# A change to a kernel

A Trainium2 kernel in raw Bass. Each change is traced through the code before it is run; then its result is given, and at the end why.

## The inputs

From the reference program:

~~~python
D_MODEL = 1024
BATCH = 1
SEQ = 256
DEPTH = 2
N_A_LAYERS = DEPTH // 2
N_B_LAYERS = DEPTH - N_A_LAYERS
DIFF_HEADS = 8
DIFF_SUB_DIM = D_MODEL // (2 * DIFF_HEADS)
DIFF_V_DIM = 2 * DIFF_SUB_DIM
SWA_Q_HEADS = 16
SWA_KV_HEADS = 2
SWA_HEAD_DIM = D_MODEL // SWA_Q_HEADS
SWA_GROUP = SWA_Q_HEADS // SWA_KV_HEADS
SWA_KV_WIDTH = SWA_KV_HEADS * SWA_HEAD_DIM
WINDOW = 128
BLOCK = 128
D_FF = 2816
ROPE_THETA = 500000.0
ROT_DIM = SWA_HEAD_DIM // 4
NORM_EPS = 1e-5
kernel_name = "yoco_diffattn_swa_sink_macaron"
_drawn_inputs = setup_inputs
def setup_inputs(seed: int = 0) -> dict:
    key = jax.random.key(seed)
    ks = iter(jax.random.split(key, 40))
    f32 = jnp.float32
    def dense(shape, fan_in):
        return jax.random.normal(next(ks), shape, f32) * (fan_in ** -0.5)
    def gain(shape):
        return 1.0 + 0.02 * jax.random.normal(next(ks), shape, f32)
    def small(shape, s):
        return s * jax.random.normal(next(ks), shape, f32)
    x = jax.random.normal(next(ks), (BATCH, SEQ, D_MODEL), f32)
    offsets = jax.random.randint(next(ks), (BATCH, 1), 0, 4096, dtype=jnp.int32)
    positions = jnp.arange(SEQ, dtype=jnp.int32)[None, :] + offsets
    return {
        "x": x,
        "positions": positions,
        "ln_ffn1": gain((DEPTH, D_MODEL)),
        "ffn1_w_gate": dense((DEPTH, D_MODEL, D_FF), D_MODEL),
        "ffn1_w_up": dense((DEPTH, D_MODEL, D_FF), D_MODEL),
        "ffn1_w_down": dense((DEPTH, D_FF, D_MODEL), D_FF),
        "ln_mix": gain((DEPTH, D_MODEL)),
        "ln_ffn2": gain((DEPTH, D_MODEL)),
        "ffn2_w_gate": dense((DEPTH, D_MODEL, D_FF), D_MODEL),
        "ffn2_w_up": dense((DEPTH, D_MODEL, D_FF), D_MODEL),
        "ffn2_w_down": dense((DEPTH, D_FF, D_MODEL), D_FF),
        "a_w_qkv": dense((N_A_LAYERS, D_MODEL, 3 * D_MODEL), D_MODEL),
        "a_w_o": dense((N_A_LAYERS, D_MODEL, D_MODEL), D_MODEL),
        "a_lambda_q1": small((N_A_LAYERS, DIFF_SUB_DIM), 0.1),
        "a_lambda_k1": small((N_A_LAYERS, DIFF_SUB_DIM), 0.1),
        "a_lambda_q2": small((N_A_LAYERS, DIFF_SUB_DIM), 0.1),
        "a_lambda_k2": small((N_A_LAYERS, DIFF_SUB_DIM), 0.1),
        "a_subln": gain((N_A_LAYERS, DIFF_V_DIM)),
        "b_w_q": dense((N_B_LAYERS, D_MODEL, D_MODEL), D_MODEL),
        "b_b_q": small((N_B_LAYERS, D_MODEL), 0.02),
        "b_sinks": small((N_B_LAYERS, SWA_Q_HEADS), 0.5),
        "b_w_o": dense((N_B_LAYERS, D_MODEL, D_MODEL), D_MODEL),
        "b_b_o": small((N_B_LAYERS, D_MODEL), 0.02),
        "kv_norm": gain((D_MODEL,)),
        "kv_w_k": dense((D_MODEL, SWA_KV_WIDTH), D_MODEL),
        "kv_b_k": small((SWA_KV_WIDTH,), 0.02),
        "kv_w_v": dense((D_MODEL, SWA_KV_WIDTH), D_MODEL),
        "kv_b_v": small((SWA_KV_WIDTH,), 0.02),
        "final_norm": gain((D_MODEL,)),
    }
def setup_inputs(seed=0):
    import zlib
    import numpy as np
    out = dict(_drawn_inputs(seed))
    spreads = {}
    factors = {'ln_ffn1': 4.238,
     'ln_ffn2': 6.343,
     'a_subln': 4.293,
     'b_b_q': 8.0,
     'b_sinks': 28.689,
     'b_b_o': 31.84,
     'kv_norm': 8.0,
     'kv_b_k': 59.708,
     'kv_b_v': 35.688,
     'final_norm': 7.506}
    for name, (base, spread) in spreads.items():
        noise = np.random.default_rng([zlib.crc32(name.encode()), seed]).standard_normal(out[name].shape)
        drawn = base * np.exp(spread * noise) if base else spread * noise
        out[name] = __import__('jax').numpy.asarray(drawn.astype(out[name].dtype))
    for name, factor in factors.items():
        out[name] = (out[name] * factor).astype(out[name].dtype)
    return out
~~~

## The kernel

This version passes the check below. Parts that the changes do not touch are left out, as marked.

~~~python
import math
from contextlib import ExitStack
import numpy as np
import concourse.bass as bass
from concourse import mybir
F32 = mybir.dt.float32
F32R = mybir.dt.float32r
BF16 = mybir.dt.bfloat16
I32 = mybir.dt.int32
ALU = mybir.AluOpType
ACT = mybir.ActivationFunctionType
AX = mybir.AxisListType
P = 128
D = 1024
# ... lines 15 to 17 left out
NPOS = SEQ // P
BANK = 512
# ... lines 20 to 29 left out
HEADS = 8
HD = 64
ROT = 16
KVW = 128
# ... lines 34 to 36 left out
SCALE = HD ** -0.5
MASKED = -3.0e38
U_FFN1_0 = 0
U_QKV = U_FFN1_0 + FFN_UNITS
# ... lines 41 to 50 left out
class Tally:
# ... lines 52 to 55 left out
    def next(self, key):
        self.n[key] = self.n.get(key, 0) + 1
        return self.last(key)
    def last(self, key):
        n = self.n.get(key, 0)
        if self.turn is not None and key in self.per_turn:
            return self.turn * self.per_turn[key] + n
        return n
    def enter(self, turn, per_turn):
        self.turn, self.per_turn, self.before = turn, per_turn, dict(self.n)
    def leave(self, turns):
        for key in set(self.n) | set(self.per_turn):
            grew = self.n.get(key, 0) - self.before.get(key, 0)
# ... lines 69 to 79 left out
def trunk(nc, a, out):
    with ExitStack() as ctx:
        def sb(name, shape, dt=F32):
            return ctx.enter_context(nc.sbuf_tensor(name, shape, dt))
        def sem(name):
            return ctx.enter_context(nc.semaphore(name))
# ... lines 86 to 90 left out
        with nc.sbuf_tensor("att_1", [P, FT * SEQ], F32) as att_1:
# ... lines 92 to 106 left out
        sinks = sb("sinks", [P, 2 * HEADS])
        negsink = sb("negsink", [P, 2 * HEADS])
# ... lines 109 to 113 left out
        inv_freq = sb("inv_freq", [P, ROT // 2])
        ang = sb("ang", [P, NPOS, ROT // 2])
        turns = sb("turns", [P, NPOS, ROT // 2])
        whole = sb("whole", [P, NPOS, ROT // 2])
        half_sin = sb("half_sin", [P, NPOS, ROT // 2])
        cos2 = sb("cos2", [P, NPOS, 2, ROT // 2])
# ... lines 120 to 126 stand in the diff
        ss_part = sb("ss_part", [P, 2])
# ... lines 128 to 134 stand in the diff
        sink_e = sb("sink_e", [P, NPOS, HEADS, 2])
        coef = sb("coef", [P, NPOS, HEADS])
        oss = sb("oss", [P, NPOS, HEADS])
        oms = sb("oms", [P, NPOS, HEADS])
        orstd = sb("orstd", [P, NPOS, HEADS])
        kvb = shared[:, 0:512].rearrange("p (t n) -> p t n", t=NPOS)
# ... lines 141 to 160 left out
        qT = att_2[:, 2 * D:4 * D].rearrange("p (k s) -> p k s", k=HEADS)
        kT_a = [f[:, 4 * D:5 * D].rearrange("p (k s) -> p k s", k=HEADS // 2) for f in (att_1, att_2)]
        pT = att_1[:, 0:2 * D].rearrange("p (r n) -> p r n", r=2)
        kv_xn = h[:, :, :].rearrange("p a n -> p (a n)")
        probs = [silu[:, :, :, :].rearrange("p a b n -> p (a b n)"),
                 h[:, :, :].rearrange("p a n -> p (a n)")]
        bank = [ctx.enter_context(nc.psum_tensor(f"bank{b}", [P, BANK], F32)) for b in range(8)]
# ... lines 168 to 181 left out
        s_filled = sem("s_filled")
        s_read = [sem(f"s_read{b}") for b in range(8)]
        s_ident = sem("s_ident")
        s_mask = sem("s_mask")
# ... lines 186 to 210 left out
        s_wo_half = sem("s_wo_half")
        s_unit_half = sem("s_unit_half")
        s_ss = sem("s_ss")
        s_rstd = sem("s_rstd")
        s_xn = sem("s_xn")
        s_dve = sem("s_dve")
        s_pool = sem("s_pool")
        s_rope = sem("s_rope")
        s_negm = sem("s_negm")
        s_mix = sem("s_mix")
        s_earg = sem("s_earg")
        s_esink = sem("s_esink")
        s_scaled = sem("s_scaled")
        s_oss = sem("s_oss")
        s_orstd = sem("s_orstd")
        s_on = sem("s_on")
        s_bo = sem("s_bo")
        s_kdup = sem("s_kdup")
# ... lines 229 to 237 left out
        def own(pos):
            return slice(P * pos, P * (pos + 1))
        def per_bank(pos):
            return BANK // (P * (pos + 1))
        def rounds(pos):
            return HEADS // per_bank(pos)
        def pair(r):
# ... lines 245 to 251 stand in the diff
        MOVES = ["ln_mix_0", "ln_ffn2_0", "kv_norm", "ln_mix_1", "ln_ffn2_1"]
        FIRST_MOVES = ["ln_mix_0", "ln_mix_1", "ln_ffn2_1"]
        def move_no(name, pos):
            return (FIRST_MOVES if pos == 0 else MOVES).index("kv_norm" if name == "ln_ffn1_1" else name)
        SECOND_ORDER = ["ln_mix_0", "ln_ffn2_0", "ln_ffn1_1", "kv_norm", "ln_mix_1", "ln_ffn2_1"]
        def y_count(name, pos, j):
# ... lines 258 to 314 left out
        filled = {}
        FILLED_PER_TURN = 2
        taken = {}
        def in_sbuf(eng, key):
            b, n = taken[key]
            eng.wait_ge(s_read[b], n)
# ... lines 321 to 330 left out
        def _(pe):
            uses = [0] * 8
            count = [0]
            def take(b, turn=None):
                if turn is not None:
                    pe.wait_ge(s_read[b], turn + uses[b])
                elif uses[b]:
                    pe.wait_ge(s_read[b], uses[b])
                uses[b] += 1
            def fill(mm, key):
                mm.then_inc(s_filled, 1)
                count[0] += 1
                filled[key] = count[0]
# ... lines 344 to 440 left out
            def ffn(f, u0, name, next_name):
# ... lines 442 to 523 left out
                if next_name:
                    if f == 0:
                        pe.wait_ge(s_gain_rows, 16 * len(RAW))
                        take(6)
                        fill(nc.tensor.transpose(bank[6][:, 0:6 * KT], gain_rows, ident[0:6 * KT, 0:6 * KT]), ("gains",))
# ... lines 529 to 536 left out
            def kv_pass(pos):
# ... lines 538 to 544 left out
                for kt in range(KT):
                    cols = slice(w * kt, w * (kt + 1))
                    for i, (xs, ws) in enumerate(((hT_hi, hi), (hT_hi, lo), (hT_lo, hi))):
                        mm = nc.tensor.matmul(bank[b][:, 0:w], xs[:, kt, own(pos)], ws[:, cols],
                                              start=(kt == 0 and i == 0), stop=(kt == KT - 1 and i == 2))
                if pos == 0:
                    mm.then_inc(s_used, 1)
                else:
                    fill(mm, ("kv",))
            def scores(layer, pos, r):
# ... lines 555 to 575 stand in the diff
            def p_transposes(layer, pos, r):
                n, nk = per_bank(pos), pos + 1
                if layer == 0:
                    pe.wait_ge(s_mix, round_no(pos, r) + 1)
                    transposes(tiles(a_mix[:, r % 2, :], 0), pair(r)[1], ("pT", 0, pos, r, 1))
                    return
                view = probs[r % 2].rearrange("p (i c k q) -> p i c k q", i=n, c=2, k=nk)
                for c, b in enumerate(pair(r)):
                    pe.wait_ge(s_scaled, 2 * round_no(pos, r) + c + 1)
                    transposes([view[:, i, c, k, :] for i in range(n) for k in range(nk)], b,
                               ("pT", 1, pos, r, c))
            def values(pos, r):
                n, nk = per_bank(pos), pos + 1
                in_sbuf(pe, ("pT", 0, pos, r, 1))
                if r % (rounds(pos) // 2) == 0:
                    in_sbuf(pe, ("qkv", 2, 2 * r // rounds(pos), pos))
                for i in range(n):
                    head = n * r + i
                    j = head // 4
                    if head % 4 == 0:
                        take(acc(pos, j))
                    for k in range(nk):
                        mm = nc.tensor.matmul(bank[acc(pos, j)][:, KVW * (head % 4):KVW * (head % 4 + 1)],
                                              pT[:, r % 2, P * (nk * i + k):P * (nk * i + k + 1)],
                                              v_a[:, k, KVW * head:KVW * (head + 1)],
                                              start=(k == 0), stop=(k == nk - 1))
                    if head % 4 == 3:
                        fill(mm, ("o", 0, pos, j))
                        note(("o", 0, pos, j), acc(pos, j))
            def turned_values(pos, r):
                n, nk = per_bank(pos), pos + 1
                j, first_head = n * r // 4, n * r % 4
                b = o_bank(1, pos, j)
                for c in range(2):
                    in_sbuf(pe, ("pT", 1, pos, r, c))
                if first_head == 0:
                    take(b)
                for i in range(0, n, 2):
                    at = P * (first_head + i)
                    for k in range(nk):
                        for c in range(2):
                            p = pT[:, r % 2, BANK * c:BANK * (c + 1)].rearrange("p (i k q) -> p i k q", i=n, k=nk)
                            mm = nc.tensor.matmul(
                                bank[b][HD * c:HD * (c + 1), at:at + 2 * P].rearrange("p (i q) -> p i q", i=2),
                                kvb[:, k, KVW + HD * j:KVW + HD * (j + 1)], p[:, i:i + 2, k, :],
                                start=(k == 0), stop=(k == nk - 1), skip_group_check=True)
                if first_head + n == 4:
                    fill(mm, ("oT", 1, pos, j))
# ... lines 624 to 627 left out
            def projected(layer, u_wo, i, pos, part=None):
                def low_parts():
                    in_sbuf(pe, ("oT", layer, pos, i // 2))
# ... lines 631 to 634 left out
            def attend_0():
# ... lines 636 to 639 left out
                scores(0, 1, 2)
# ... lines 641 to 643 left out
                scores(0, 1, 3)
# ... lines 645 to 662 left out
            def attend_1():
# ... lines 664 to 666 left out
                in_sbuf(pe, ("qT_b", 1, 0))
                scores(1, 1, 0)
# ... lines 669 to 672 left out
                scores(1, 1, 1)
                p_transposes(1, 1, 0)
                wo(1, 0)
                scores(1, 1, 2)
                p_transposes(1, 1, 1)
                turned_values(1, 0)
                scores(1, 1, 3)
# ... lines 680 to 693 left out
            def warm(n):
                for _ in range(n):
                    nc.tensor.transpose(bank[3][:, 0:P], ident[:, :], ident[:, :])
# ... lines 697 to 699 left out
            fill(nc.tensor.transpose(bank[2][:, 0:KT], first_rows, ident[0:KT, 0:KT]), ("first",))
# ... lines 701 to 714 left out
            def qk_ready(pos):
                for which in range(2):
                    for j in range(2):
                        in_sbuf(pe, ("qkT", which, pos, j))
            for part in range(3):
                u0 = U_QKV + 4 * part
                for pos in range(NPOS):
                    for i in range(4):
# ... lines 723 to 729 left out
                        if (part, pos, i) == (1, 0, 3):
                            qk_transposes(0, 0)
                        if (part, pos, i) == (1, 1, 0):
                            qk_transposes(0, 1)
                        if part < 2:
                            continue
# ... lines 736 to 742 stand in the diff
                        if (pos, i) == (0, 2):
                            qk_transposes(1, 1)
                        if (pos, i) == (1, 0):
                            p_transposes(0, 0, 0)
                        if (pos, i) == (1, 1):
                            values(0, 0)
                            p_transposes(0, 0, 1)
                            qk_ready(1)
                            scores(0, 1, 0)
                        if (pos, i) == (1, 2):
                            values(0, 1)
                            scores(0, 1, 1)
# ... lines 755 to 758 left out
            for pos in range(NPOS):
                for i in range(4):
# ... lines 761 to 773 left out
                    if (pos, i) == (1, 0):
                        in_sbuf(pe, ("kT",))
                        in_sbuf(pe, ("qT_b", 0, 0))
                        q_transposes(0, 1, 6)
                        scores(1, 0, 0)
                    if (pos, i) == (1, 1):
                        in_sbuf(pe, ("qT_b", 0, 1))
                        scores(1, 0, 1)
# ... lines 782 to 786 left out
        def _(sp):
            def load(u, parts, turn=None):
# ... lines 789 to 791 left out
                for i, (dst, src) in enumerate(parts):
# ... lines 793 to 827 left out
            def ffn(f, u0, name, w_gate, w_up, w_down, l, *vectors):
                gate = w_gate[l].rearrange("(k p) f -> p k f", p=P)
                up = w_up[l].rearrange("(k p) f -> p k f", p=P)
                def unit(u, half, col, turn=None):
                    dst = raw[:, slot(u), :].rearrange("p (k g c) -> p k g c", k=4, g=2)
                    load(u, [(dst[:, :, i, :], w[:, 4 * half:4 * half + 4, bass.ds(col, CH)])
                             for i, w in enumerate((gate, up))], turn)
# ... lines 835 to 913 left out
            def vector(name):
                src = {"b_b_q": a["b_b_q"][0:1], "b_b_o": a["b_b_o"][0:1], "final_norm": a["final_norm"].unsqueeze(0)}[name]
# ... lines 916 to 918 left out
                sp.dma_start(vec[:, n, :], src.to_broadcast([P, D])).then_inc(s_vec[n], 16)
            def load_x(pos, j):
                cols = slice(BANK * j, BANK * (j + 1))
# ... lines 922 to 928 left out
            load(U_KV, [(dst[:, :, i, :], a[w].rearrange("(k p) n -> p k n", p=P))
                        for i, w in enumerate(("kv_w_k", "kv_w_v"))])
# ... lines 931 to 940 left out
        def _(pool):
            t = Tally()
            def link(ins):
                ins.then_inc(s_pool, 1)
                pool.wait_ge(s_pool, t.next("pool"))
            link(nc.gpsimd.memset(ident[:, :], 0.0))
            nc.gpsimd.affine_select(out=ident[:, :], in_=ident[:, :], compare_op=ALU.not_equal, fill=1.0,
                                    base=0, pattern=[[-1, P]], channel_multiplier=1).then_inc(s_ident, 1)
            nc.gpsimd.memset(mhalf[:, :], -0.5).then_inc(s_ident, 1)
            pool.wait_ge(s_ident, 2)
            def norm_scale(pos):
                pool.wait_ge(s_ss, t.next("ss"))
                link(nc.gpsimd.tensor_scalar(ms[:, pos:pos + 1], ss[:, pos:pos + 1], 1.0 / D, EPS,
                                             ALU.mult, ALU.add))
                nc.gpsimd.tensor_tensor(rstd[:, pos:pos + 1], ms[:, pos:pos + 1], mhalf[:, 0:1],
# ... lines 956 to 965 stand in the diff
            nc.gpsimd.affine_select(out=mask_b[:, 0, :], in_=mask_b[:, 0, :], compare_op=ALU.is_gt, fill=MASKED,
                                    base=0, pattern=[[1, P]], channel_multiplier=-1).then_inc(s_mask, 1)
            for i in range(ROT // 2):
                freq = float(np.float32(THETA ** (-2.0 * i / ROT)))
                nc.gpsimd.memset(inv_freq[:, i:i + 1], freq).then_inc(s_pool, 1)
                t.next("pool")
            pool.wait_ge(s_last_hT[1], 16 * H_READS)
            for pos in range(NPOS):
                pool.dma_start(pos_i[:, pos:pos + 1], a["positions"][0, own(pos)].unsqueeze(1)).then_inc(s_pos, 16)
            for i, name in enumerate(("a_lambda_q1", "a_lambda_k1", "a_lambda_q2", "a_lambda_k2")):
                pool.dma_start(lams[:, i, :], a[name][0:1].to_broadcast([P, HD])).then_inc(s_small, 16)
            pool.dma_start(gsub[:, :], a["a_subln"][0:1].to_broadcast([P, KVW])).then_inc(s_small, 16)
            pool.dma_start(sinks[:, :], a["b_sinks"][0:1].to_broadcast([P, 2 * HEADS])).then_inc(s_small, 16)
            for i, name in enumerate(("kv_b_k", "kv_b_v")):
                pool.dma_start(bkv[:, KVW * i:KVW * (i + 1)],
                               a[name].unsqueeze(0).to_broadcast([P, KVW])).then_inc(s_small, 16)
            for i, name in enumerate(RAW):
# ... lines 983 to 987 left out
            link(nc.gpsimd.tensor_copy(pos_f[:, :], pos_i[:, :]))
            for pos in range(NPOS):
                link(nc.gpsimd.tensor_scalar(ang[:, pos, :], inv_freq[:, :], pos_f[:, pos:pos + 1], None, ALU.mult))
            NEAREST = 1.5 * 2.0 ** 23
            for unit in (4096.0, 1.0):
                link(nc.gpsimd.tensor_scalar(turns[:, :, :], ang[:, :, :], 1.0 / (2 * math.pi * unit), NEAREST,
                                             ALU.mult, ALU.add))
                link(nc.gpsimd.tensor_scalar(turns[:, :, :], turns[:, :, :], -NEAREST, None, ALU.add))
                for part in split_2pi():
                    link(nc.gpsimd.tensor_scalar(whole[:, :, :], turns[:, :, :], part * unit, None, ALU.mult))
                    link(nc.gpsimd.tensor_tensor(ang[:, :, :], ang[:, :, :], whole[:, :, :], ALU.subtract))
# ... lines 999 to 1002 left out
            link(nc.gpsimd.tensor_tensor(lamp, pairs[:, :, 0, :], pairs[:, :, 1, :], ALU.mult))
            w = HD // 2
            while w:
                dst = lamd[:, :].unsqueeze(2) if w == 1 else lamp[:, :, 0:w]
                ins = nc.gpsimd.tensor_tensor(dst, lamp[:, :, 0:w], lamp[:, :, w:2 * w], ALU.add)
                if w > 1:
                    link(ins)
                w //= 2
            ins.then_inc(s_lamd, 1)
            nc.gpsimd.tensor_scalar(gsub[:, :], gsub[:, :], 1.0 - LAMBDA_INIT, None, ALU.mult).then_inc(s_table, 1)
            nc.gpsimd.tensor_scalar(negsink[:, :], sinks[:, :], -1.0, None, ALU.mult).then_inc(s_table, 1)
            pool.wait_ge(s_trig, 2)
            link(nc.gpsimd.tensor_tensor(turns[:, :, :], half_sin[:, :, :], half_sin[:, :, :], ALU.mult))
            link(nc.gpsimd.tensor_scalar(cos2[:, :, 0, :], turns[:, :, :], -2.0, 1.0, ALU.mult, ALU.add))
            nc.gpsimd.tensor_copy(cos2[:, :, 1, :], cos2[:, :, 0, :]).then_inc(s_table, 1)
            nc.gpsimd.tensor_scalar(sin2[:, :, 0, :], sin2[:, :, 1, :], -1.0, None, ALU.mult).then_inc(s_table, 1)
            pool.wait_ge(s_lame, 1)
            link(nc.gpsimd.tensor_tensor(neglam[:, :], lame[:, 1:2], lame[:, 0:1], ALU.subtract))
            nc.gpsimd.tensor_scalar(neglam[:, :], neglam[:, :], -LAMBDA_INIT, None, ALU.add).then_inc(s_table, 1)
            def rope(view, n, pos):
                half = ROT // 2
                c = cos2[:, pos, :, :].rearrange("p a b -> p (a b)").unsqueeze(1).to_broadcast([P, n, ROT])
                straight, crossed = rot[:, 0, 0:n, :], rot[:, 1, 0:n, :]
                if t.last("rope"):
                    pool.wait_ge(s_rope, t.last("rope"))
                nc.gpsimd.tensor_tensor(straight, view[:, :, 0:ROT], c, ALU.mult).then_inc(s_pool, 1)
                t.next("pool")
                for i in range(2):
                    nc.gpsimd.tensor_tensor(crossed[:, :, half * i:half * (i + 1)],
                                            view[:, :, half * (1 - i):half * (2 - i)],
                                            sin2[:, pos, i:i + 1, :].to_broadcast([P, n, half]),
                                            ALU.mult).then_inc(s_pool, 1)
                    t.next("pool")
                pool.wait_ge(s_pool, t.last("pool"))
                return nc.gpsimd.tensor_tensor(view[:, :, 0:ROT], straight, crossed, ALU.add)
# ... lines 1038 to 1040 left out
            for which, view in enumerate((q_a, k_a)):
                for pos in range(NPOS):
                    for j in range(2):
                        in_sbuf(pool, ("qkv", which, j, pos))
                        cols = slice(BANK * j, BANK * (j + 1))
                        rope(view[:, pos, cols].rearrange("p (g d) -> p g d", d=HD), HEADS, pos).then_inc(s_rope, 1)
                        t.next("rope")
            def sub_norm_scale(pos, j):
                heads = slice(4 * j, 4 * j + 4)
                pool.wait_ge(s_oss, half_no(pos, j))
                link(nc.gpsimd.tensor_scalar(oms[:, pos, heads], oss[:, pos, heads], 1.0 / (2 * HD), EPS,
                                             ALU.mult, ALU.add))
                nc.gpsimd.tensor_tensor(orstd[:, pos, heads], oms[:, pos, heads], mhalf[:, 0:4],
# ... lines 1054 to 1061 left out
            for pos in range(NPOS):
                in_sbuf(pool, ("kv", pos))
                keys = kvb[:, pos, 0:KVW].rearrange("p (g d) -> p g d", d=HD)
                link(rope(keys, 2, pos))
                for e in range(2):
                    ins = nc.gpsimd.tensor_copy(kdup[:, pos, :, e, :], keys)
                ins.then_inc(s_kdup, 1)
            norm_scale(0)
            norm_scale(1)
            for pos in range(NPOS):
                for j in range(2):
                    in_sbuf(pool, ("q_b", j, pos))
                    cols = slice(BANK * j, BANK * (j + 1))
                    rope(xn[:, pos, cols].rearrange("p (g d) -> p g d", d=HD), HEADS, pos).then_inc(s_rope, 1)
# ... lines 1076 to 1082 left out
        def _(act):
# ... lines 1084 to 1097 left out
            def junk_free():
                for key, done in (("ss", s_ss), ("oss", s_oss)):
                    if t.last(key):
                        act.wait_ge(done, t.last(key))
# ... lines 1102 to 1120 left out
            def landed_hi(name, pos, j):
                act.wait_ge(s_x_landed[pos][j], 16 * H_READS * (move_no(name, pos) + 1))
                for kt in range(4 * j, 4 * j + 4):
                    nc.scalar.activation(squares(x_parts(name)[0], pos, kt), landed_tile(pos, kt), ACT.Copy,
                                         scale=gain_column(name, kt)).then_inc(s_land_hi[pos], 1)
            def ffn(f, u0, name, aside=None):
                def silu_gate(pos, j, g, turn=None):
                    if pos == 0:
                        n = filled["gu", f, g, j]
                        act.wait_ge(s_filled, n if turn is None else turn * FILLED_PER_TURN + n)
# ... lines 1131 to 1133 left out
                    nc.scalar.activation(silu_of(pos, j, g), bank[acc(pos, j)][:, 0:CH], ACT.Silu,
                                         scale=rstd[:, pos:pos + 1]).then_inc(s_silu, 1)
# ... lines 1136 to 1201 left out
            def boundary(key, u0, name):
                square(0, key)
                split(u0)
                if name == "ln_mix_0":
                    in_sbuf(act, ("gains",))
# ... lines 1207 to 1210 left out
                split(u0 + 3)
                square(1, key)
            def copy_bank(dst, b, sem_full, n, scale=1.0):
                act.wait_ge(sem_full, n)
                return nc.scalar.activation(dst, bank[b][:, :], ACT.Copy, scale=scale)
            def transposed(dst, b, key):
# ... lines 1217 to 1223 stand in the diff
                    for i in range(n):
                        head = n * r + i
                        if layer == 1 and (c, i) == (1, 0):
# ... lines 1227 to 1234 stand in the diff
                for c in (1,) if layer == 0 else (0, 1):
                    at = 0 if layer == 0 else BANK * c
                    transposed(pT[:, r % 2, at:at + BANK], pair(r)[c], ("pT", layer, pos, r, c))
            def first_split(kt):
                part = [kt0 <= kt < kt1 for kt0, kt1 in FIRST_PARTS].index(True)
                act.wait_ge(first_full(part), 32)
                nc.scalar.activation(tile_of(w_hi, kt), tile_of(raw, kt), ACT.Copy
                                     ).then_inc(s_hi if kt % 4 == 3 else s_part_hi, 1)
            def first_hi(pos, j):
                in_sbuf(act, ("xT", "ln_ffn1_0", pos, j))
# ... lines 1245 to 1263 left out
            def tables():
                act.wait_ge(s_fold, 1)
                nc.scalar.activation(half_sin[:, :, :], ang[:, :, :], ACT.Sin, scale=0.5).then_inc(s_trig, 1)
                nc.scalar.activation(sin2[:, :, 1, :], ang[:, :, :], ACT.Sin).then_inc(s_trig, 1)
                act.wait_ge(s_lamd, 1)
                nc.scalar.activation(lame[:, :], lamd[:, :], ACT.Exp).then_inc(s_lame, 1)
            ffn(0, U_FFN1_0, "ln_ffn1_0", tables)
            boundary(("down", 0), U_QKV, "ln_mix_0")
            def projection(part, pos, j, dst):
                if part == 0:
                    act.wait_ge(s_rstd, rstd_count("ln_mix_0", pos))
                scale = rstd[:, pos:pos + 1]
                if pos == 0:
                    ins = copy_bank(dst, acc(0, j), s_filled, filled["qkv", part, j], scale)
                else:
                    ins = copy_bank(dst, acc(1, j), s_used, U_QKV + 4 * part + 2 * j + 2, scale)
                ins.then_inc(s_read[acc(pos, j)], 1)
# ... lines 1281 to 1317 left out
            def o_squares(pos, j):
                in_sbuf(act, ("o", 0, pos, j))
                junk_free()
                t.next("oss")
                for head in range(4 * j, 4 * j + 4):
                    ins = nc.scalar.activation(junk[:, KVW * head:KVW * (head + 1)],
                                               xn[:, pos, KVW * head:KVW * (head + 1)], ACT.Square,
                                               accum_out=oss[:, pos, head:head + 1])
                ins.then_inc(s_oss, 1)
            def o_hi(layer, pos, j):
                act.wait_ge(s_filled, filled["oT", layer, pos, j])
# ... lines 1329 to 1405 left out
            act.wait_ge(s_ss, t.last("ss"))
# ... lines 1407 to 1413 left out
            nc.scalar.activation(xn[:, 1, 0:BANK], xn[:, 1, 0:BANK], ACT.Copy, scale=rstd[:, 1:2]).then_inc(s_last, 1)
# ... lines 1415 to 1417 left out
        def _(dve):
            t = Tally()
            def link(ins):
                ins.then_inc(s_dve, 1)
                dve.wait_ge(s_dve, t.next("dve"))
# ... lines 1423 to 1434 left out
            def x_gained(name, key, last=True):
                for j, b in enumerate(x_banks(0)):
                    dve.wait_ge(s_filled, filled[("xT", *key, j)])
                    nc.vector.tensor_tensor(y_of(name, j).rearrange("p (t s) -> p t s", t=4),
                                            bank[b][:, :].rearrange("p (t s) -> p t s", t=4),
                                            gain_of(name, j).unsqueeze(2).to_broadcast([P, 4, P]),
                                            ALU.mult).then_inc(s_read[b] if last else s_y, 1)
# ... lines 1442 to 1447 left out
            def landed_lo(name, pos):
                hi, lo = x_parts(name)
                for kt in range(KT):
                    dve.wait_ge(s_land_hi[pos], hi_count(name, pos, kt))
                    ins = nc.vector.scalar_tensor_tensor(out=squares(lo, pos, kt), in0=landed_tile(pos, kt),
# ... lines 1453 to 1455 left out
                    if kt % 4 == 3:
                        ins.then_inc(s_y_lo[pos], 1)
            def residual_turned(key, pos, scale, u_last, u_between=None):
                if pos == 0:
                    dve.wait_ge(s_filled, filled[key])
                else:
                    dve.wait_ge(s_used, u_last + 1)
                for j in range(2):
                    cols = slice(BANK * j, BANK * (j + 1))
                    nc.vector.scalar_tensor_tensor(out=x[:, pos, cols], in0=bank[acc(pos, j)][:, :], scalar=scale,
                                                   in1=x[:, pos, cols], op0=ALU.mult,
                                                   op1=ALU.add).then_inc(s_read[acc(pos, j)], 1)
                    in_sbuf(dve, (*key, pos, j))
                    if pos == 0 and key == ("wo", 1):
                        dve.wait_ge(s_filled, filled["pT", 1, 1, 2 + j, 1])
# ... lines 1471 to 1475 left out
            def residual(key, pos, scale, u_last):
                if pos == 0:
                    dve.wait_ge(s_filled, filled[key])
                else:
                    dve.wait_ge(s_used, u_last + 1)
                for j in range(2):
                    cols = slice(BANK * j, BANK * (j + 1))
                    nc.vector.scalar_tensor_tensor(out=x[:, pos, cols], in0=bank[acc(pos, j)][:, :], scalar=scale,
                                                   in1=x[:, pos, cols], op0=ALU.mult,
                                                   op1=ALU.add).then_inc(s_read[acc(pos, j)], 1)
            def boundary(key, u_last, u0, name, scale=0.5):
                residual_turned(key, 0, scale, u_last)
                if name == "ln_mix_0":
                    dve.wait_ge(s_filled, filled["gains",])
                    nc.vector.tensor_copy(gains[:, :], bank[6][:, 0:6 * KT]).then_inc(s_read[6], 1)
# ... lines 1491 to 1500 left out
            def add_bias(dst, pos, b, w, bias):
                nc.vector.scalar_tensor_tensor(out=dst, in0=bank[b][:, 0:w], scalar=rstd[:, pos:pos + 1], in1=bias,
                                               op0=ALU.mult, op1=ALU.add).then_inc(s_read[b], 1)
            def ffn(f, u0, name):
                def mul(pos, j, g=0):
                    dve.wait_ge(s_silu, t.next("silu"))
                    b = acc(pos, j)
                    nc.vector.scalar_tensor_tensor(out=h[:, pos, CH * j:CH * (j + 1)], in0=bank[b][:, CH:2 * CH],
                                                   scalar=rstd[:, pos:pos + 1], in1=silu_of(pos, j, g),
                                                   op0=ALU.mult, op1=ALU.mult).then_inc(s_read[b], 1)
                def h_turned(pos, g, turn=0):
                    b, n = taken["gu", f, g, 1, pos]
                    dve.wait_ge(s_read[b], n + turn)
# ... lines 1514 to 1516 left out
                def h_lo(pos, g, turn=0):
                    dve.wait_ge(s_hipart, t.next("hipart"))
# ... lines 1519 to 1523 left out
                def h_last_turned(pos):
                    b, n = taken["gu", f, H_BLOCKS, 0, pos]
                    dve.wait_ge(s_read[b], n)
# ... lines 1527 to 1529 left out
                def h_last_lo(pos):
                    dve.wait_ge(s_hipart, t.next("hipart"))
# ... lines 1532 to 1535 left out
                def turn_of(g, turn=None):
# ... lines 1537 to 1549 left out
                    if g == 0 and name == "ln_ffn1_1":
                        dve.wait_ge(s_filled, filled["kv",])
# ... lines 1552 to 1590 left out
                split(u0 + 26)
                h_lo(1, 4)
                for i in range(27, 30):
                    split(u0 + i)
                h_last_lo(0)
                h_last_lo(1)
                for i in range(30, 33):
# ... lines 1598 to 1618 stand in the diff
                in_sbuf(dve, ("scores", 0, pos, r, 1))
                link(nc.vector.reciprocal(rden[:, pos, heads, :], den[:, pos, heads, :]))
                link(nc.vector.scalar_tensor_tensor(out=coef[:, pos, heads], in0=den[:, pos, heads, 0],
                                                    scalar=neglam[:, 0:1], in1=rden[:, pos, heads, 1],
                                                    op0=ALU.mult, op1=ALU.mult))
                p = probs[r % 2].rearrange("p (i c k) -> p i c k", i=n, c=2)
                for i in range(n):
                    head = n * r + i
                    ins = nc.vector.scalar_tensor_tensor(out=a_mix[:, r % 2, keys * i:keys * (i + 1)],
                                                         in0=p[:, i, 1, :], scalar=coef[:, pos, head:head + 1],
                                                         in1=p[:, i, 0, :], op0=ALU.mult, op1=ALU.add)
                ins.then_inc(s_mix, 1)
# ... lines 1631 to 1643 stand in the diff
            def output(pos, j):
                heads, b = slice(4 * j, 4 * j + 4), acc(pos, j)
                dve.wait_ge(s_filled, filled["o", 0, pos, j])
                w, r = 2 * HD, rden[:, pos, heads, 0]
                n = BANK // w
                nc.vector.tensor_tensor(
                    xn[:, pos, BANK * j:BANK * (j + 1)].rearrange("p (n d) -> p n d", n=n),
                    bank[b][:, :].rearrange("p (n d) -> p n d", n=n),
                    r.unsqueeze(2).to_broadcast([P, n, w]), ALU.mult).then_inc(s_read[b], 1)
            def sub_norm(pos, j):
                dve.wait_ge(s_orstd, half_no(pos, j))
                for head in range(4 * j, 4 * j + 4):
                    o = xn[:, pos, KVW * head:KVW * (head + 1)]
                    ins = nc.vector.scalar_tensor_tensor(out=o, in0=o, scalar=orstd[:, pos, head:head + 1],
                                                         in1=gsub[:, :], op0=ALU.mult, op1=ALU.mult)
                ins.then_inc(s_on, 1)
            def o_lo(layer, pos, j):
                b = o_bank(layer, pos, j)
                dve.wait_ge(s_o_hi, o_count(layer, pos, j))
                nc.vector.tensor_tensor(xT_lo[:, 4 * j:4 * j + 4, own(pos)],
                                        bank[b][:, :].rearrange("p (k s) -> p k s", k=4),
                                        xT_hi[:, 4 * j:4 * j + 4, own(pos)].bitcast(F32),
                                        ALU.subtract).then_inc(s_read[b], 1)
# ... lines 1667 to 1691 left out
            def first_gained(pos, j):
                b = x_banks(pos)[j]
                dve.wait_ge(s_filled, filled["xT", "ln_ffn1_0", pos, j])
                nc.vector.tensor_tensor(xn[:, pos, BANK * j:BANK * (j + 1)].rearrange("p (k s) -> p k s", k=4),
                                        bank[b][:, :].rearrange("p (k s) -> p k s", k=4),
                                        first[:, 4 * j:4 * j + 4].unsqueeze(2).to_broadcast([P, 4, P]),
                                        ALU.mult).then_inc(s_read[b], 1)
            def first_lo(pos, j):
                dve.wait_ge(s_hipart, t.next("hipart"))
                tile = slice(4 * j, 4 * j + 4)
# ... lines 1702 to 1712 left out
            dve.wait_ge(s_filled, filled["first",])
            nc.vector.tensor_copy(first, bank[2][:, 0:KT]).then_inc(s_first, 1)
# ... lines 1715 to 1769 left out
            x_gained("kv_norm", ("down", 1), last=False)
# ... lines 1771 to 1785 left out
            def queries(pos, j):
                cols = slice(BANK * j, BANK * (j + 1))
                if pos == 0:
                    dve.wait_ge(s_filled, filled["q_b", j])
                else:
                    dve.wait_ge(s_used, U_WQ + 2 * j + 2)
# ... lines 1792 to 1798 stand in the diff
                                        ALU.add).then_inc(s_earg, 1)
            def biased(pos):
                vo, n = vec_of("b_b_o")
                dve.wait_ge(s_vec[vo], n)
                nc.vector.tensor_tensor(x[:, pos, :], x[:, pos, :], vec[:, vo, :], ALU.add).then_inc(s_bo, 1)
            def heads_maxima(pos, r):
                maxima(1, pos, r)
# ... lines 1806 to 1838 left out
            nc.vector.scalar_tensor_tensor(out=xn[:, 0, :], in0=x[:, 0, :], scalar=rstd[:, 0:1], in1=vec[:, v, :],
                                           op0=ALU.mult, op1=ALU.mult).then_inc(s_xn, 1)
            for j in range(2):
                cols = slice(BANK * j, BANK * (j + 1))
                if j == 0:
                    dve.wait_ge(s_filled, filled["down", 3, 0])
                else:
                    dve.wait_ge(s_used, N_UNITS)
                nc.vector.scalar_tensor_tensor(out=x[:, 1, cols], in0=bank[acc(1, j)][:, :], scalar=0.5,
                                               in1=x[:, 1, cols], op0=ALU.mult, op1=ALU.add).then_inc(s_res, 1)
                if j == 0:
                    dve.wait_ge(s_res, 1)
                    nc.vector.tensor_tensor(xn[:, 1, cols], x[:, 1, cols], vec[:, v, cols],
                                            ALU.mult).then_inc(s_last_gained, 1)
            dve.wait_ge(s_part_ss, 2)
            nc.vector.tensor_scalar(ms[:, 1:2], ss_part[:, 0:1], ss_part[:, 1:2], EPS, ALU.add,
                                    ALU.add).then_inc(s_part_ss, 1)
            dve.wait_ge(s_rstd, rstd_count("final_norm", 1))
            nc.vector.scalar_tensor_tensor(out=xn[:, 1, BANK:D], in0=x[:, 1, BANK:D], scalar=rstd[:, 1:2],
                                           in1=vec[:, v, BANK:D], op0=ALU.mult, op1=ALU.mult).then_inc(s_xn, 1)
# ... lines 1859 to 1875 left out
~~~

## The check

Each version is built for the chip and then run in the instruction-level simulator with its race detector on. The run must end, and the outputs must be finite and agree with the reference within bounds. A version can fail by a data race, a semaphore race, a deadlock, NaN or inf, wrong values, a read of memory that it has not written, or a refusal by the build. The simulator fills memory that was never written with NaN and refuses most reads of bytes that still belong to an earlier tile. The race detector takes semaphore waits and drains, with what follows from them, as order. Queue order serves between TensorE's matmuls and transposes, except in the row-tile case below; on another engine it does not order a compute instruction's write after an earlier compute instruction's read, whatever the distance. It also counts as data races, when nothing orders them, two engines on one PSUM bank and 32-partition quadrant, reads included; two matmuls from different row tiles of one tiling mode into one bank and quadrant; and two Pool instructions in which different Q7 cores both read or both write the same 16 partitions, the cores being counted from each operand's start partition. A wait on an engine's compute instruction covers its earlier compute instructions. Most reads of SBUF or PSUM bytes last written under another tensor's name are refused, padding included.

## Change 1, to the kernel above

~~~diff
--- before.py
+++ after.py
@@ -120,7 +120,6 @@
         sin2 = sb("sin2", [P, NPOS, 2, ROT // 2])
         rot = sb("rot", [P, 2, 2 * HEADS, ROT])
         ident = sb("ident", [P, P])
-        identb = sb("identb", [P, P], BF16)
         mask_a = sb("mask_a", [P, 2, P], BF16)
         mask_b = sb("mask_b", [P, 2, P], BF16)
         ss = sb("ss", [P, NPOS])
@@ -128,7 +127,6 @@
         ms = sb("ms", [P, NPOS])
         rstd = sb("rstd", [P, NPOS])
         mhalf = sb("mhalf", [P, HEADS])
-        mx = sb("mx", [P, NPOS, HEADS, 2])
         negm = sb("negm", [P, NPOS, HEADS, 2])
         den = sb("den", [P, NPOS, HEADS, 2])
         rden = sb("rden", [P, NPOS, HEADS, 2])
@@ -245,7 +243,9 @@
             return (4, 5) if r % 2 == 0 else (6, 7)
         def round_no(pos, r):
             return r + pos * rounds(0)
-        ROUNDS = rounds(0) + rounds(1)
+        def negm_count(layer, pos, r, c, i):
+            n = per_bank(pos)
+            return 2 * HEADS * (NPOS * layer + pos) + 2 * n * r + n * c + i + 1
         NORMS = ["ln_ffn1_0", "ln_mix_0", "ln_ffn2_0", "kv_norm", "ln_ffn1_1", "ln_mix_1", "ln_ffn2_1",
                  "final_norm"]
         RAW = ["ln_mix_0", "ln_ffn2_0", "kv_norm", "ln_ffn1_1", "ln_mix_1", "ln_ffn2_1"]
@@ -555,21 +555,15 @@
                 if layer == 1 and pos == 1 and r == 2:
                     in_sbuf(pe, ("qT_b", 1, 1))
                 n, keys = per_bank(pos), P * (pos + 1)
-                mask = mask_a if layer == 0 else mask_b
-                first_block = 1 if layer == 0 else 1 - pos
-                masked = P * (2 - first_block)
-                mask = mask[:, first_block:2, :].rearrange("p b k -> p (b k)").unsqueeze(1).to_broadcast([P, n, masked])
                 for b in pair(r):
                     take(b)
-                    nc.tensor.matmul(bank[b][:, :].rearrange("p (n k) -> p n k", n=n)[:, :, keys - masked:keys],
-                                     identb[:, :], mask, start=True, stop=False, skip_group_check=True)
                 for i in range(n):
                     head = n * r + i
                     for c, b in enumerate(pair(r)):
                         rows = slice(HD * c, HD * (c + 1))
                         kT = kT_a[head // 4][rows, head % 4, 0:keys] if layer == 0 else kT_b[rows, head // 4, 0:keys]
                         mm = nc.tensor.matmul(bank[b][:, keys * i:keys * (i + 1)], qT[rows, head, own(pos)], kT,
-                                              start=False, stop=(i == n - 1), skip_group_check=True)
+                                              start=(i == 0), stop=(i == n - 1), skip_group_check=True)
                         if i == n - 1:
                             fill(mm, ("scores", layer, pos, r, c))
                             note(("scores", layer, pos, r, c), b)
@@ -736,7 +730,6 @@
                         if (pos, i) == (0, 0):
                             qk_transposes(1, 0)
                         if (pos, i) == (0, 1):
-                            pe.wait_ge(s_mask, 4)
                             qk_ready(0)
                             scores(0, 0, 0)
                             scores(0, 0, 1)
@@ -956,10 +949,8 @@
                                         ALU.pow).then_inc(s_rstd, 1)
             norm_scale(0)
             norm_scale(1)
-            for m in (identb[:, :], mask_a[:, :, :], mask_b[:, :, :]):
+            for m in (mask_a[:, :, :], mask_b[:, :, :]):
                 link(nc.gpsimd.memset(m, 0.0))
-            nc.gpsimd.affine_select(out=identb[:, :], in_=identb[:, :], compare_op=ALU.not_equal, fill=1.0,
-                                    base=0, pattern=[[-1, P]], channel_multiplier=1).then_inc(s_mask, 1)
             for m in (mask_a, mask_b):
                 nc.gpsimd.affine_select(out=m[:, 1, :], in_=m[:, 1, :], compare_op=ALU.is_ge, fill=MASKED,
                                         base=0, pattern=[[-1, P]], channel_multiplier=1).then_inc(s_mask, 1)
@@ -1217,7 +1208,6 @@
                 copy_bank(dst, b, s_filled, filled[key]).then_inc(s_read[b], 1)
             def exps(layer, pos, r):
                 sinks_of = slice(per_bank(pos) * r, per_bank(pos) * (r + 1))
-                act.wait_ge(s_negm, ROUNDS * layer + round_no(pos, r) + 1)
                 n, keys = per_bank(pos), P * (pos + 1)
                 p = probs[r % 2].rearrange("p (i c k) -> p i c k", i=n, c=2)
                 for c, b in enumerate(pair(r)):
@@ -1227,8 +1217,9 @@
                             act.wait_ge(s_earg, round_no(pos, r) + 1)
                             e = sink_e[:, pos, sinks_of, :]
                             nc.scalar.activation(e, e, ACT.Exp).then_inc(s_esink, 1)
+                        act.wait_ge(s_negm, negm_count(layer, pos, r, c, i))
                         ins = nc.scalar.activation(p[:, i, c, :], bank[b][:, keys * i:keys * (i + 1)], ACT.Exp,
-                                                   bias=negm[:, pos, head, c:c + 1], scale=SCALE,
+                                                   bias=negm[:, pos, head, c:c + 1], scale=-1.0,
                                                    accum_out=den[:, pos, head, c:c + 1])
                     ins.then_inc(s_read[b], 1)
             def p_transposed(layer, pos, r):
@@ -1598,21 +1589,17 @@
                     split(u0 + i)
             def maxima(layer, pos, r):
                 n, keys = per_bank(pos), P * (pos + 1)
-                heads = slice(n * r, n * (r + 1))
+                mask = (mask_a, mask_b)[layer][:, 1 - pos:2, :].rearrange("p b k -> p (b k)")
+                if (layer, pos, r) == (0, 0, 0):
+                    dve.wait_ge(s_mask, 3)
                 for c, b in enumerate(pair(r)):
                     dve.wait_ge(s_filled, filled["scores", layer, pos, r, c])
-                    nc.vector.tensor_reduce(mx[:, pos, heads, c], bank[b][:, :].rearrange("p (i k) -> p i k", i=n),
-                                            AX.X, ALU.max).then_inc(s_dve, 1)
-                    t.next("dve")
-                dve.wait_ge(s_dve, t.last("dve"))
-                if layer == 0:
-                    ins = nc.vector.tensor_scalar(negm[:, pos, heads, :], mx[:, pos, heads, :], -SCALE, None, ALU.mult)
-                else:
-                    sink = negsink[:, :].rearrange("p (h c) -> p h c", c=2)
-                    ins = nc.vector.scalar_tensor_tensor(out=negm[:, pos, heads, :], in0=mx[:, pos, heads, :],
-                                                         scalar=-SCALE, in1=sink[:, heads, :],
-                                                         op0=ALU.mult, op1=ALU.min)
-                ins.then_inc(s_negm, 1)
+                    for i in range(n):
+                        head = n * r + i
+                        s = bank[b][:, keys * i:keys * (i + 1)]
+                        least = -MASKED if layer == 0 else negsink[:, 2 * head + c:2 * head + c + 1]
+                        nc.vector.tensor_tensor_reduce(s, s, mask, -SCALE, least, ALU.add, ALU.min,
+                                                       negm[:, pos, head, c:c + 1]).then_inc(s_negm, 1)
             def combine(pos, r):
                 n, keys = per_bank(pos), P * (pos + 1)
                 heads = slice(n * r, n * (r + 1))
@@ -1631,13 +1618,13 @@
             def scaled(pos, r):
                 n, keys = per_bank(pos), P * (pos + 1)
                 heads = slice(n * r, n * (r + 1))
+                p = probs[r % 2].rearrange("p (i c k) -> p i c k", i=n, c=2)
                 dve.wait_ge(s_esink, round_no(pos, r) + 1)
-                in_sbuf(dve, ("scores", 1, pos, r, 1))
-                link(nc.vector.tensor_tensor(den[:, pos, heads, :], den[:, pos, heads, :],
-                                             sink_e[:, pos, heads, :], ALU.add))
-                link(nc.vector.reciprocal(rden[:, pos, heads, :], den[:, pos, heads, :]))
-                p = probs[r % 2].rearrange("p (i c k) -> p i c k", i=n, c=2)
                 for c in range(2):
+                    in_sbuf(dve, ("scores", 1, pos, r, c))
+                    link(nc.vector.tensor_tensor(den[:, pos, heads, c], den[:, pos, heads, c],
+                                                 sink_e[:, pos, heads, c], ALU.add))
+                    link(nc.vector.reciprocal(rden[:, pos, heads, c], den[:, pos, heads, c]))
                     nc.vector.tensor_tensor(p[:, :, c, :], p[:, :, c, :],
                                             rden[:, pos, heads, c].unsqueeze(2).to_broadcast([P, n, keys]),
                                             ALU.mult).then_inc(s_scaled, 1)
@@ -1792,7 +1779,7 @@
                 dve.wait_ge(s_rstd, rstd_count("ln_mix_1", pos))
                 add_bias(xn[:, pos, cols], pos, acc(pos, j), BANK, vec[:, v, cols])
             def sink_minus_max(pos, r):
-                dve.wait_ge(s_negm, ROUNDS + round_no(pos, r) + 1)
+                dve.wait_ge(s_negm, negm_count(1, pos, r, 1, per_bank(pos) - 1))
                 heads = slice(per_bank(pos) * r, per_bank(pos) * (r + 1))
                 nc.vector.tensor_tensor(sink_e[:, pos, heads, :], negm[:, pos, heads, :],
                                         sinks[:, :].rearrange("p (h c) -> p h c", c=2)[:, heads, :],
~~~

### Trace

1. The diff, hunk by hunk.
 - a) Removes SBUF `identb` ([P, P], BF16).
 - b) Removes `mx`.
 - c) Replaces `ROUNDS` with `negm_count(layer, pos, r, c, i)`, a count for `s_negm`.
 - d) `scores`: drops the mask matmul into each bank of `pair(r)` (4,5 or 6,7); the first head's matmul now has `start=(i == 0)`.
 - e) Drops PE's `pe.wait_ge(s_mask, 4)`.
 - f) Pool: no memset or select of `identb`; one `s_mask` increment fewer.
 - g) `exps`: the one `s_negm` wait per round moves inside the loop, per (c, i); `scale` becomes -1.0.
 - h) `maxima`: one `tensor_tensor_reduce` per head, in place in PSUM, reading a mask and writing `negm`, each incrementing `s_negm`; DVE waits `s_mask` 3.
 - i) `scaled`: the denominator sum and reciprocal are done per c.
 - j) `sink_minus_max`: new `s_negm` target.

2. Removed names. `identb` had its readers in the removed matmul and its writers in the removed Pool lines. `mx` was read only by the old `maxima` among the printed lines. `ROUNDS` was used in `exps` and `sink_minus_max`, both rewritten. Uses in left-out lines cannot be checked.

3. `negm_count` against the increments. HEADS = 8, BANK = 512, P = 128. For pos 0, `per_bank` = 4 and there are 2 rounds; for pos 1, `per_bank` = 2 and there are 4 rounds. Each round gives 2n increments: 8 x 2 = 16 for pos 0, and 4 x 4 = 16 for pos 1, matching `2 * HEADS` per (layer, pos). First trip (0,0,0,0,0): 1. Trip (0,0,0,1,0): 4 + 1 = 5, the fifth instruction. Middle (0,1,2,1,1): 16 + 8 + 2 + 2 = 28. Last (1,1,3,1,1): 48 + 12 + 2 + 2 = 64 = all increments. Only DVE increments `s_negm`, so the counts are sound if the rounds run in the order of pos and r, which the old `round_no` count also needed.

4. Does PE accumulate correctly with no mask matmul? For pos 0, bank 4: the head at i = 0 has `start=True` and writes columns 0:128 of all 128 partitions. By the Trainium skill's PSUM page that clears the written-bits over the whole 2 KiB bank on the quadrants written. Heads i = 1..3 have `start=False`, land on disjoint columns with clear bits, and overwrite. For pos 1 the pieces are 256 + 256 columns. Row tiles: c = 0 uses rows 0:64 into the first bank of the pair and c = 1 uses rows 64:128 into the second, so each bank sees one row tile in a round. Reuse goes through `take(b)`, which waits on `s_read[b]`. This closes.

5. Mask readiness. Pool increments `s_mask` for `mask_a` block 1, `mask_b` block 1 and `mask_b` block 0: 3. `dve.wait_ge(s_mask, 3)` at (0,0,0) meets all of them, and the memsets precede with `link`. Block 0 of `mask_a` stays 0. All later rounds follow on DVE. PE no longer reads masks, so its removed wait protects nothing.

6. Mask shape. pos 0: `[:, 1:2, :]` gives 128 elements, equal to keys = 128. pos 1: `[:, 0:2, :]` gives 256, equal to keys = 256. Layer 0, pos 1, block 0 is zero, so only the last 128 keys are causal-masked, as before. Layer 1 has the window in block 0, as before.

7. Arithmetic. The instruction's visible intent is s' = (s + mask) * -0.125 and `negm` = min(least, min s'). A masked s' is about +3.75e37, finite. ACT computes exp(-s' + negm) = exp(0.125 s - max), with masked entries 0. Layer 1 starts the minimum at -sink, the same as the old `min`. Values agree with the old formula.

8. Operand legality. in0 is PSUM fp32, in1 is SBUF BF16: one PSUM tensor input. The output is PSUM fp32, a 4-byte dtype. `least` is an immediate or a [P,1] fp32 pointer. `negm` is SBUF. Nothing here is refused by a stated rule.

9. Who else is on the bank while DVE works? DVE for c = 0, pos 0, round 0 issues four instructions on bank 4: i = 0 on columns 0:128, i = 1 on 128:256, i = 2 on 256:384, i = 3 on 384:512. Each is followed by `.then_inc(s_negm, 1)` with no wait between them. ACT runs `act.wait_ge(s_negm, negm_count(layer, pos, r, c, i))`. For i = 0 the target is 1. Once DVE's first instruction completes, ACT's `activation` reads `bank[b][:, 0:128]` of bank 4. DVE's second instruction meanwhile reads and writes `bank[b][:, 128:256]`, still bank 4, on all four quadrants.

10. Is there any line that holds DVE back, or ACT? DVE's waits in the loop are `s_filled` for the scores only, and that is per c, before i. ACT's next wait, target 2, comes before its second read, not its first. So ACT's read for i = 0 and DVE's instruction for i = 1 have no order in either direction. The same holds for i = 1 against 2 and 2 against 3, and for pos 1 with two 256-column halves.

11. Do disjoint columns excuse it? The Trainium skill's PSUM page says two engines on one bank and quadrant collide even at different columns, reads included. The check counts that pair as a data race. In the old code `act.wait_ge(s_negm, ROUNDS * layer + round_no(pos, r) + 1)` stood before any read and was met only after both banks' reductions, which closed it. The new per-head wait reopens it.

12. Remaining places. c = 0 exps against c = 1 reductions use different banks, so they are clean. PE's retake of a bank waits for ACT's last exp, which itself waited on the last DVE write of that bank. `scaled`: `in_sbuf` for c comes before `den[..., c]` is read, `s_esink` before `sink_e`, and each `link` orders the reciprocal. `sink_minus_max` waits for (c = 1, i = n-1), the round's last increment, before reading `negm`. No deadlock: DVE does not wait on ACT inside `maxima`.

13. Weighing. The counts, mask coverage, written-bits and values close. What does not close is ACT's exp of one head beside DVE's reduction of the next in the same bank and quadrants, first met in round (0, 0, 0) on bank 4. It is unordered by construction, so the race detector should report it there. The remaining doubt is a build refusal of the new instruction form, which no stated rule supports. The forecast is a data race on a PSUM bank.

Verdict before the run: it fails with a data race (chance of passing: 6 in 100).

### Result

The version failed with a data race.

~~~text
PsumBankConflict: PSUM bank conflict (core 0): Activation READ(bank4) and the earlier DVE WRITE(bank4) both use PSUM bank 4, partitions 0-31, and nothing orders them: the earlier instruction is DVE instruction #140 and engine Activation is only synchronized with DVE instructions through #135.
Prior Instruction I-6685 : DVE TENSOR_TENSOR_REDUCE_ADD_MIN out=[dt.float32@bank4_set+384:[[512, 128], [1, 128]], dt.float32@negm_set+6:[[32, 128], [1, 1]]] in=[dt.float32@bank4_set+384:[[512, 128], [1, 128]], dt.bfloat16@mask_a_set+128:[[256, 128], [1, 128]], 300000000000000000000000000000000000000, -0.125] isa_opcode=174 verify=True op_name=TENSOR_TENSOR_REDUCE_ADD_MIN rd1_en=True subdim=0 shape=CustomDveShape.TTSS imm2=0.0 row=1 perf_max=0 stateful=False 
Current Instruction I-5460 : ACT Activation wait:S[s_negm]>=1 out=[dt.float32@silu_set:[[1024, 128], [1, 128]], dt.float32@den_set:[[32, 128], [1, 1]]] in=[dt.float32@bank4_set:[[512, 128], [1, 128]], dt.float32@negm_set:[[32, 128], [1, 1]], -1, 0] func=ActivationFunctionType.Exp 
~~~

## Trying a fix

Step 10 of the trace found this. The message's Activation read of bank4 waits only for `s_negm` >= 1, while DVE #140, columns 384:512 and `negm` offset 6, is head i = 3. ACT must wait for that bank's last reduction, i = n - 1.

~~~diff
--- before.py
+++ after.py
@@ -1218,5 +1218,5 @@
                             e = sink_e[:, pos, sinks_of, :]
                             nc.scalar.activation(e, e, ACT.Exp).then_inc(s_esink, 1)
-                        act.wait_ge(s_negm, negm_count(layer, pos, r, c, i))
+                        act.wait_ge(s_negm, negm_count(layer, pos, r, c, n - 1))
                         ins = nc.scalar.activation(p[:, i, c, :], bank[b][:, keys * i:keys * (i + 1)], ACT.Exp,
                                                    bias=negm[:, pos, head, c:c + 1], scale=-1.0,
~~~

In round (0, 0, 0) the targets become 4 for bank 4 and 8 for bank 5, so every in-place DVE write of a bank precedes ACT's first read of it. DVE reaches these counts without waiting on ACT inside `maxima`, so no cycle appears. Bank 5's reductions may still run beside bank 4's exps, which is legal. The per-half work in `scaled` and the new instruction's values, never reached so far, carry the remaining risk. Chance of passing: 86 in 100.

The patched version passed the check.

The pass confirms that the wait on head `n - 1` of each bank removes the conflict, and that the new instruction's values and the per-half work in `scaled` pass in the simulator; the patched version was not run on a chip. The patch cures the fault. It gives up the overlap of exponentials and reductions within one bank, which is the unsafe part; bank 5 may still be reduced beside bank 4's exponentials. The printed lines show no other place to mend.

## Why change 1 failed

The deciding rule is the check's, and the Trainium skill's PSUM page gives it too: two engines may not use one bank and 32-partition quadrant unordered, whatever the columns. Before the change, the wait once per round stood ahead of every exponential and was met only after both banks had been reduced.

A chip is at risk too (not run): the PSUM page measured ScalarE reads with VectorE accesses on one bank × quadrant raising `PSUM_COLLISION`, with wrong data, when they overlap in time.

The trace in hindsight. The forecast was right, and steps 9 to 11 decided it. The message names head 3 of bank 4 rather than head 1, a later member of the same unordered set. The result settles step 13's doubt about a build refusal, since the instruction was built and ran. Step 3's assumption about round order rests on left-out lines. The failing run stopped in layer 0, so it tested no final values; the patched version passed the whole check, with both layers and the output values.

To carry over. When one wait per round is split into one per slice of a PSUM bank, check whether the producing engine is still on other slices of that bank while the consumer reads; bank and quadrant count, not columns.
